# A change to a kernel

A Trainium2 kernel in Tile. Each change is traced through the code before it is run; then its result is given, and at the end why.

## The inputs

From the reference program:

~~~python
D_MODEL = 1024
BATCH = 1
SEQ = 1024
DEPTH = 2
MEM_LEN = 256
N_BRANCH = 4
BRANCH_W = 512
BLOCK_Q = 128
A_GROUPS = 4
A_CHUNK = 128
A_GW = BRANCH_W // A_GROUPS
B_HEADS = 8
B_KV = 2
B_GQ = B_HEADS // B_KV
B_HD = 64
CMP_LEN = 32
CMP_STRIDE = 16
SEL_LEN = 64
SEL_N = 8
WIN = 256
C_HEADS = 8
C_HD = 64
M_HEADS = 4
M_HD = BRANCH_W // M_HEADS
ROPE_THETA = 10000.0
EPS = 1e-6
NEG = -1e30
BIG = 1e9
IN_SIZES = (
    BRANCH_W, BRANCH_W, BRANCH_W,
    B_HEADS * B_HD, B_KV * B_HD, B_KV * B_HD, B_KV * B_HD,
    B_KV * B_HD, B_KV * B_HD, B_KV * B_HD, B_HEADS * 3, BRANCH_W,
    C_HEADS * C_HD, C_HEADS * C_HD, C_HEADS * C_HD, C_HEADS, BRANCH_W,
    M_HEADS * M_HD, BRANCH_W,
)
D_IN = int(sum(IN_SIZES))
IN_SPLITS = tuple(int(c) for c in np.cumsum(IN_SIZES)[:-1])
kernel_name = 'hybrid_gmlp_nsa_fox_mem_block'
_drawn_inputs = setup_inputs
def setup_inputs(seed: int = 0) -> dict:
    key = jax.random.key(seed)
    k = jax.random.split(key, 21)
    f32 = jnp.float32
    nrm = lambda kk, shape, sc: jax.random.normal(kk, shape, f32) * sc
    L, D = DEPTH, D_MODEL
    return {
        'x': nrm(k[0], (BATCH, SEQ, D), 1.0),
        'mem': nrm(k[1], (BATCH, MEM_LEN, D), 1.0),
        'w_in': nrm(k[2], (L, D, D_IN), D ** -0.5),
        'g_pre': 1.0 + nrm(k[3], (L, D), 0.02),
        'g_post': 1.0 + nrm(k[4], (L, D), 0.02),
        'g_mem': 1.0 + nrm(k[5], (L, D), 0.02),
        'w_mem_kv': nrm(k[6], (L, D, 2 * BRANCH_W), D ** -0.5),
        'a_ln_g': 1.0 + nrm(k[7], (L, BRANCH_W), 0.02),
        'a_ln_b': nrm(k[8], (L, BRANCH_W), 0.02),
        'a_ws': nrm(k[9], (L, A_GROUPS, A_CHUNK, A_CHUNK), A_CHUNK ** -0.5),
        'a_bs': 1.0 + nrm(k[10], (L, A_GROUPS, A_CHUNK), 0.1),
        'b_cmp_pos_k': nrm(k[11], (L, CMP_LEN, B_HD), 0.02),
        'b_cmp_w1_k': nrm(k[12], (L, CMP_LEN * B_HD, B_HD), (CMP_LEN * B_HD) ** -0.5),
        'b_cmp_w2_k': nrm(k[13], (L, B_HD, B_HD), B_HD ** -0.5),
        'b_cmp_pos_v': nrm(k[14], (L, CMP_LEN, B_HD), 0.02),
        'b_cmp_w1_v': nrm(k[15], (L, CMP_LEN * B_HD, B_HD), (CMP_LEN * B_HD) ** -0.5),
        'b_cmp_w2_v': nrm(k[16], (L, B_HD, B_HD), B_HD ** -0.5),
        'c_fbias': 2.0 + nrm(k[17], (L, C_HEADS), 0.5),
        'w_br': nrm(k[18], (L, N_BRANCH, BRANCH_W, D), BRANCH_W ** -0.5),
        'w_gate': nrm(k[19], (L, D, N_BRANCH, D), D ** -0.5),
        'w_o': nrm(k[20], (L, D, D), D ** -0.5),
    }
def setup_inputs(seed=0):
    import zlib
    import numpy as np
    out = dict(_drawn_inputs(seed))
    spreads = {}
    factors = {'g_mem': 8.0,
     'a_ln_g': 30.481,
     'a_ln_b': 32.847,
     'b_cmp_pos_k': 64.0,
     'b_cmp_pos_v': 42.43,
     'a_bs': 4.124,
     'b_cmp_w1_k': 6.227,
     'b_cmp_w2_k': 6.236,
     'c_fbias': 3.513}
    for name, (base, spread) in spreads.items():
        noise = np.random.default_rng([zlib.crc32(name.encode()), seed]).standard_normal(out[name].shape)
        drawn = base * np.exp(spread * noise) if base else spread * noise
        out[name] = jnp.asarray(drawn.astype(out[name].dtype))
    for name, factor in factors.items():
        out[name] = (out[name] * factor).astype(out[name].dtype)
    return out
~~~

## The kernel

This version passes the check below. Parts that the changes do not touch are left out, as marked.

~~~python
from bisect import bisect
import numpy as np
import concourse.bass as bass
import concourse.tile as tile
from concourse import mybir
import concourse._compat as _compat
def _warn_once_fixed(msg, *args, **kwargs):
    kwargs.pop("level", None)
_compat.warn_once_per_call_stack = _warn_once_fixed
_compat.log.warn_once_per_call_stack = _warn_once_fixed
bass.log.warn_once_per_call_stack = _warn_once_fixed
F32 = mybir.dt.float32
R32 = mybir.dt.float32r
AF = mybir.ActivationFunctionType
OP = mybir.AluOpType
AX = mybir.AxisListType
PSUM = bass.MemoryType.PSUM
DRAM = bass.MemoryType.DRAM
D = 1024
S = 1024
DEPTH = 2
MEM = 256
EPS = 1e-6
NEG = -1e30
BIG = 1e9
FAR = 3.0e38
OFF = dict(a_u=0, a_v=512, a_z=1024, b_q=1536, b_kc=2048, b_vc=2176, b_ks=2304, b_vs=2432,
           b_kw=2560, b_vw=2688, b_g=2816, b_z=2840, c_q=3352, c_k=3864, c_v=4376,
           c_f=4888, c_z=4896, m_q=5408, m_z=5920)
def weight_plan():
    r = np.arange
    plan = {}
    def cols(name, src, c):
        plan[name] = (src, "A", np.asarray(c))
    def wide(name, src, c):
        for half in range(2):
            plan[f"{name}_{half}"] = (src, f"B{half}", np.asarray(c))
# ... lines 38 to 73 left out
PLAN = weight_plan()
WIDX = {name: i for i, name in enumerate(PLAN)}
NW = len(PLAN)
# ... lines 77 to 79 left out
        src = {"in": w_in[l], "mem": w_mem[l], "gate": w_gate[l].reshape(D, 4 * D), "o": w_o[l]}
# ... lines 81 to 95 left out
def constants():
# ... lines 97 to 100 left out
    c = {"cos": np.tile(np.cos(ang), (4, 1)).astype(f), "sin": np.tile(np.sin(ang), (4, 1)).astype(f)}
# ... lines 102 to 138 left out
def order_slots(tc):
    from concourse.tile_scheduler_rust import get_on_chip_tiles_written_by_instruction as written
    first, last = {}, {}
    for ins in list(tc.nc.cur_bb.bb.instructions):
        for t in written(ins):
# ... lines 144 to 149 left out
            if prev is not None and prev is not ins:
                same = prev.engine == ins.engine
                cls = mybir.DependencyClass.NoSync if same else mybir.DependencyClass.Sync
                tc.add_manual_dep(ins, prev.name, mybir.DependencyInfo(cls, mybir.DependencyReason.DATA),
                                  reason="slots in program order")
STEP, SLACK = 4, 5.0
FILL = "u0 y6 y7 c0 y0 u1 w2 w3 m0 c1 b0 u2 w4 y1 m1 w5 c2 b1 u3 w6 w7 m2 y2 b2 c3 y3 m3 y4"
class Net:
    def __init__(self, tc, a, out, depth=DEPTH, dbg=None):
        self.tc, self.nc, self.a, self.out, self.depth = tc, tc.nc, a, out, depth
        self.dbg = dbg or {}
    def weight(self, name):
        nc = self.nc
        raw = self.pwr.tile([128, 1024], F32, name="wr")
        nc.sync.dma_start(raw, self.a["wt"][self.l, WIDX[name]])
        hi = self.pwh.tile([128, 1024], R32, name="wh")
        lo = self.pwl.tile([128, 1024], R32, name="wl")
        nc.scalar.activation(hi, raw, AF.Copy)
        n = 512 if name[:2] in ("mk", "mv") else 1024
        nc.gpsimd.tensor_sub(lo[:, :n], raw[:, :n], hi.bitcast(F32)[:, :n])
        if n < 1024:
            nc.vector.tensor_sub(lo[:, n:], raw[:, n:], hi.bitcast(F32)[:, n:])
        return hi, lo
    def a_form(self, name):
        hi, lo = self.weight(name)
        v = "p (k c) -> p k c"
        return hi.rearrange(v, c=128), lo.rearrange(v, c=128)
    def b_form(self, name):
        his, los = [], []
        for half in range(2):
            hi, lo = self.weight(f"{name}_{half}")
            his.append(hi.rearrange("p (k c) -> p k c", c=256))
            los.append(lo.rearrange("p (k c) -> p k c", c=256))
        return (lambda k: his[k // 4][:, k % 4, :]), (lambda k: los[k // 4][:, k % 4, :])
    def mm3(self, out, pairs):
        nc, n = self.nc, len(pairs)
        for k, (ah, al, bh, bl) in enumerate(pairs):
            ins = nc.tensor.matmul(out, ah, bh, start=k == 0, stop=False)
            if self.pace and k % self.pace[2] == 0:
                self.follow(ins)
            nc.tensor.matmul(out, ah, bl, start=False, stop=False)
            nc.tensor.matmul(out, al, bh, start=False, stop=k == n - 1)
    def mark(self, ins, weight):
        self.marks.append((ins.ins, (self.marks[-1][1] if self.marks else 0.0) + weight))
    def follow(self, ins):
        n, total, step, slack = self.pace
        self.pace = (n + 1, total, step, slack)
        at = self.marks[-1][1] * n / total - slack
        k = bisect([m[1] for m in self.marks], at) - 1
        if k >= 0:
            same = mybir.DependencyInfo(mybir.DependencyClass.NoSync, mybir.DependencyReason.DATA)
            self.tc.add_manual_dep(ins.ins, self.marks[k][0].name, same, reason="pace")
    def proj(self, w, c, rows=128):
        hi, lo = w
        pt = self.pj()
        self.mm3(pt[:rows], [(hi[:, k, :rows], lo[:, k, :rows], self.hh[c][:, k, :], self.hl[c][:, k, :]) for k in range(8)])
        return pt
    def proj_t(self, w, i):
        hi, lo = w
        c, t = divmod(i, 4)
        sl = slice(t * 128, t * 128 + 128)
        pt = self.pj()
        self.mm3(pt[:, :256], [(self.hh[c][:, k, sl], self.hl[c][:, k, sl], hi(k), lo(k)) for k in range(8)])
        return pt[:, :256]
    def st(self, name, dtype=F32):
        if self.early:
            self.turn += 1
            if self.turn % 3 and self.early is True:
                return self.ppp.tile([128, 512], dtype, name=name, tag="p")
        return self.pst.tile([128, 512], dtype, name=name, tag="st")
    def pj(self):
        self.bank += 1
        if self.early and self.bank % 5 in (1, 2, 4):
            return self.ps.tile([128, 512], F32, name="s")
        return self.ppj.tile([128, 512], F32, name="pj")
    def hot(self):
        return self.tc.high_priority(offset=1000000)
    def move(self, out, in_):
        f = lambda x: x.bitcast(F32) if x.dtype == R32 else x
        self.nc.sync.dma_start(f(out), f(in_))
    def split(self, hi, lo, src, scale=1.0, pool=False):
        nc = self.nc
        nc.scalar.activation(hi, src, AF.Copy, scale=scale)
        if scale == 1.0:
            (nc.gpsimd if pool else nc.vector).tensor_sub(lo, src, hi.bitcast(F32))
        else:
            nc.vector.scalar_tensor_tensor(lo, src, scale, hi.bitcast(F32), op0=OP.mult, op1=OP.subtract)
    def silu2(self, z, ps):
        nc = self.nc
        with self.hot():
            nc.scalar.activation(z, ps, AF.Tanh, scale=0.5)
            nc.vector.scalar_tensor_tensor(z, z, 1.0, ps, op0=OP.add, op1=OP.mult)
    def gelu2(self, out, ps, n):
        nc = self.nc
        t = self.st("ge")[:, :n]
        with self.hot():
            nc.scalar.activation(t, ps, AF.Square)
            nc.vector.scalar_tensor_tensor(t, t, 1.0 / 0.044715, ps, op0=OP.add, op1=OP.mult)
            nc.scalar.activation(t, t, AF.Tanh, scale=0.044715 * 0.7978845608028654)
            nc.vector.scalar_tensor_tensor(out, t, 1.0, ps, op0=OP.add, op1=OP.mult)
    def rstd(self, x, eps, act):
        nc = self.nc
        ms = self.psm.tile([128, 1], F32, name="ms")
        if act:
            ss = self.psm.tile([128, 2], F32, name="ss")
            for i in range(2):
                sq = self.pcs.tile([128, 512], F32, name="sq", tag=("co", "si")[i])
                nc.scalar.activation(sq, x[:, i * 512:(i + 1) * 512], AF.Square, accum_out=ss[:, i:i + 1])
            nc.vector.tensor_add(ms, ss[:, 0:1], ss[:, 1:2])
            nc.vector.tensor_scalar(ms, ms, 1.0 / 1024, eps, op0=OP.mult, op1=OP.add)
        else:
            st = self.psm.tile([128, 2, 6], F32, name="bns")
            for i in range(2):
                nc.vector.bn_stats(st[:, i, :], x[:, i * 512:(i + 1) * 512])
            mv = self.psm.tile([128, 2], F32, name="bna")
            nc.vector.bn_aggr(mv, st)
            nc.vector.tensor_mul(ms, mv[:, 0:1], mv[:, 0:1])
            nc.vector.scalar_tensor_tensor(ms, ms, eps, mv[:, 1:2], op0=OP.add, op1=OP.add)
        r = self.psm.tile([128, 1], F32, name="rstd")
        nc.gpsimd.tensor_tensor(r, ms, self.mhalf, op=OP.pow)
        return r
    def norm_t(self, src, g, n_t, tag, put):
        nc = self.nc
        gb = []
        for i in range(n_t):
            x = self.pvv.tile([128, 1024], F32, name="x", tag="slot")
            nc.sync.dma_start(x, src[i * 128:(i + 1) * 128, :])
            if i == 0:
                for q in range(2):
                    t = self.ptp.tile([128, 512], F32, name="gb", tag=tag)
                    nc.sync.dma_start(t, g[q * 512:q * 512 + 512].partition_broadcast(128))
                    gb.append(t)
            r = self.rstd(x, EPS, i % 2 == 1)
            for q in range(2):
                xq = x[:, q * 512:q * 512 + 512]
                nc.vector.scalar_tensor_tensor(xq, xq, r, gb[q], op0=OP.mult, op1=OP.mult)
                pt = self.ppt.tile([128, 4, 128], F32, name="pt")
                for k in range(4):
                    nc.tensor.transpose(pt[:, k, :], xq[:, k * 128:(k + 1) * 128], self.ident)
                hi, lo = put(i, q)
                self.split(hi, lo, pt)
    def layer(self, l):
        nc, tc, a = self.nc, self.tc, self.a
        self.l = l
        p = lambda n, b: tc.tile_pool(name=n, bufs=b, reuse_waits="tile")
        nb = self.bufs
        with p("qq", nb["qq"]) as self.pqq, p("cb", nb["cb"]) as self.pcb, p("cd", 2) as self.pcd, \
                p("pp", nb["pp"]) as self.ppp, p("yt", 2) as self.pyt, p("kk", nb["kk"]) as self.pkk, \
                p("vv", nb["vv"]) as self.pvv, p("tp", 2) as self.ptp:
            for st in self.stages:
                getattr(self, st)()
        if self.do_merge:
            self.merge()
    def prenorm(self):
        def put(i, q):
            c, t = divmod(i, 4)
            s = (slice(None), slice(q * 4, q * 4 + 4), slice(t * 128, t * 128 + 128))
            return self.hh[c][s], self.hl[c][s]
        self.hh = [self.phh.tile([128, 8, 512], R32, name=f"hh{c}") for c in range(2)]
        self.hl = [self.phh.tile([128, 8, 512], R32, name=f"hl{c}") for c in range(2)]
        with self.hot():
            self.norm_t(self.xsrc, self.a["g_pre"][self.l], 8, "pth", put)
    def logits(self):
        nc, a = self.nc, self.a
        raw = self.pwr.tile([128, 1024], F32, name="wr")
        nc.sync.dma_start(raw, a["wt"][self.l, WIDX["fg"]])
        raw = raw.rearrange("p (k c) -> p k c", c=128)
        w = self.pwh.tile([128, 1024], R32, name="wh").rearrange("p (k c) -> p k c", c=128)
        nc.scalar.activation(w[:, :, :64], raw[:, :, :64], AF.Copy)
        nc.gpsimd.tensor_sub(w[:, :, 64:], raw[:, :, :64], w[:, :, :64].bitcast(F32))
        fb = self.plc.tile([40, 1], F32, name="fb")
        nc.sync.dma_start(fb[32:40], a["fb"][self.l])
        self.sg = self.plc.tile([128, 8, 24], F32, name="sg")
        last = None
        for c in range(2):
            pq = self.pj()
            for k in range(8):
                nc.tensor.matmul(pq, w[:, k], self.hh[c][:, k, :], start=k == 0, stop=False)
                nc.tensor.matmul(pq, w[:, k], self.hl[c][:, k, :], start=False, stop=k == 7)
            ps = self.st("fp")
            with self.hot():
                nc.scalar.activation(ps[:64], pq[64:], AF.Copy)
                nc.vector.tensor_add(ps[:64], ps[:64], pq[:64])
            t, u, o = self.st("fg"), self.st("fu"), self.st("fo")
            f, m = t[32:40], u[32:40]
            with self.hot():
                nc.scalar.activation(t[0:24], ps[0:24], AF.Tanh, scale=0.5)
                nc.scalar.activation(f, ps[32:40], AF.Abs, bias=fb[32:40])
                nc.vector.tensor_scalar(m, ps[32:40], fb[32:40], 0.0, op0=OP.add, op1=OP.min)
            nc.scalar.activation(f, f, AF.Exp, scale=-1.0)
            self.log1p(f, f)
            nc.vector.tensor_sub(f, f, m)
            nc.vector.tensor_tensor_scan(o[32:40], f, f, 0.0 if last is None else last[32:40, 511:512],
                                         op0=OP.add, op1=OP.max)
            last = o
            nc.sync.dma_start(self.cneg[:, c * 512:(c + 1) * 512], o[32:40])
            pt = self.ppt.tile([128, 4, 128], F32, name="pt")
            for i in range(4):
                nc.tensor.transpose(pt[:, i, :24], t[0:24, i * 128:(i + 1) * 128], self.ident[0:24, 0:24])
            nc.vector.tensor_scalar(self.sg[:, c * 4:(c + 1) * 4, :], pt[:, :, :24], 0.5, 0.5, op0=OP.mult, op1=OP.add)
    def log1p(self, out, e):
        nc = self.nc
        u, inv = self.st("lp0")[32:40], self.st("lp1")[32:40]
        nc.vector.tensor_scalar_add(u, e, 1.0)
        nc.vector.scalar_tensor_tensor(e, u, 1.0, e, op0=OP.subtract, op1=OP.subtract)
        nc.scalar.activation(u, u, AF.Ln)
        nc.scalar.activation(inv, u, AF.Exp, scale=-1.0)
        nc.vector.tensor_mul(e, e, inv)
        nc.vector.tensor_sub(out, u, e)
    def scores(self, q, kd, kl, rows, i, k0, k1, bias, negm, l):
        nc = self.nc
        tq = slice(i * 128, i * 128 + 128)
        pieces, init, col = [], FAR, 0
        for b0 in range(k0, k1, 512):
            n = min(512, k1 - b0)
            ps = self.ps.tile([128, 512], F32, name="s")
            w = max(n, 256)
            self.mark(nc.tensor.matmul(ps[:, :w], q[:, tq], kd[:, b0:b0 + w], start=True, stop=False), 1 + n / 128)
            nc.tensor.matmul(ps[:, :w], q[rows, tq], kl[rows, b0:b0 + w], start=False, stop=True)
            p = self.ppp.tile([128, 512], F32, name="p")
            for off, m, ba in bias(b0, n):
                v = lambda x: x[:, off:off + m] if len(ba.shape) == 2 else x[:, off:off + m].rearrange("p (a b) -> p a b", b=64)
                nc.vector.tensor_tensor_reduce(v(p), v(ps), ba, scale=-1.0, scalar=init, op0=OP.add, op1=OP.min,
                                               accum_out=negm[:, col:col + 1])
                init, col = negm[:, col:col + 1], col + 1
            pieces.append((p, b0, n))
        for x, (p, b0, n) in enumerate(pieces):
            nc.scalar.activation(p[:, :n], p[:, :n], AF.Exp, bias=init, scale=-1.0, accum_out=l[:, x:x + 1])
        return pieces
    def turn_and_sum(self, o, items):
        nc = self.nc
        banks, used = [[]], 0
        for it in items:
            n = 128 * len(it["t"])
            if used + n > 512:
                banks.append([])
                used = 0
            banks[-1].append((used, it))
            used += n
        first = True
        for nb, bank in enumerate(banks):
            pt = self.ppt.tile([128, 4, 128], F32, name="pt").rearrange("p a b -> p (a b)")
            for off, it in bank:
                if "pre" in it:
                    it["pre"]()
                for x, (t, src) in enumerate(it["t"]):
                    nc.tensor.transpose(pt[:it.get("rows", 128), off + x * 128:off + x * 128 + 128], src, self.ident)
                n = off + 128 * len(it["t"])
            hi = self.ptp.tile([128, 512], R32, name="pth")
            lo = self.ptp.tile([128, 512], R32, name="ptl")
            n0 = 0
            if "rows" in bank[0][1]:
                n0 = 128 * len(bank[0][1]["t"])
                self.split(hi[:64, :n0], lo[:64, :n0], pt[:64, :n0])
            if n > n0:
                self.split(hi[:, n0:n], lo[:, n0:n], pt[:, n0:n])
            full = [z for z in bank if len(z[1]["t"]) == 2]
            part = [z for z in bank if len(z[1]["t"]) == 1]
            order = [(z, hi) for z in full] + [(z, w) for z in part for w in (hi, lo)] + [(z, lo) for z in full]
            for k, ((off, it), w) in enumerate(order):
                m, t0 = 128 * len(it["t"]), it["t"][0][0] * 128
                nc.tensor.matmul(o[:, t0:t0 + m], it["v"], w[:it.get("rows", 128), off:off + m], start=first,
                                 stop=nb == len(banks) - 1 and k == len(order) - 1)
                first = False
    def head_out(self, o, par, j, dst):
        nc = self.nc
        r, other = (slice(0, 64), slice(64, 128)) if par == 0 else (slice(64, 128), slice(0, 64))
        t = self.pyt.tile([128, 256], F32, name="yt")
        nc.scalar.activation(t[r], o[other, :256], AF.Copy)
        nc.vector.tensor_add(t[r], t[r], o[r, :256])
        nc.sync.dma_start(dst[r, j * 256:(j + 1) * 256], t[r])
    def scale(self, pcs, l, gate=(None, None)):
        nc = self.nc
        r = self.psm.tile([128, 2], F32, name="r")
        if len(pcs[0]) == len(pcs[1]) == 1:
            nc.vector.reciprocal(r, l[:, :, 0])
        elif len(pcs[0]) == 1:
            nc.vector.tensor_add(l[:, 1, 0:1], l[:, 1, 0:1], l[:, 1, 1:2])
            nc.vector.reciprocal(r, l[:, :, 0])
        else:
            nc.vector.tensor_add(r, l[:, :, 0], l[:, :, 1])
            nc.vector.reciprocal(r, r)
        for x in range(2):
            for t, b0, n in pcs[x]:
                if gate[x] is None:
                    nc.vector.tensor_scalar_mul(t[:, :n], t[:, :n], r[:, x:x + 1])
                else:
                    nc.vector.tensor_scalar(t[:, :n], t[:, :n], r[:, x:x + 1], gate[x], op0=OP.mult, op1=OP.mult)
    def put_values(self, name, h0):
        w = self.b_form(name)
        for i in range(8):
            self.value_tile(w, i, h0)
    def value_tile(self, w, i, h0):
        ps = self.proj_t(w, i)
        t = self.st("vs", R32).rearrange("p (h d) -> p h d", d=128)
        with self.hot():
            self.split(t[:, :, 0:64], t[:, :, 64:128], ps.rearrange("p (a b) -> p a b", b=64))
        self.move(self.vd[h0:h0 + 4, :, i, :].rearrange("h p d -> p h d"), t)
    def get(self, pool, src, name):
        t = pool.tile([128, 1024], R32, name=name, tag="slot")
        self.move(t, src)
        return t
    def get_v(self, h):
        return self.get(self.pvv, self.vd[h].rearrange("p b d -> p (b d)"), "v").rearrange("p (b d) -> p b d", d=128)
    def get_twice(self, src):
        t = self.pkk.tile([128, 1024], R32, name="kd", tag="slot")
        for r in (0, 64):
            self.move(t[r:r + 64], src)
        return t
    def fox(self):
        self.put_values("cv1", 4)
        self.fox_proj(0)
        self.early = False
        self.compress()
        for p in range(4):
            self.fox_pair(p)
            if p < 3:
                self.fox_proj(p + 1)
# ... lines 468 to 488 left out
    def fox_pair(self, p):
        nc = self.nc
        kl = self.get(self.pkk, self.kld[p], "kl")
        for x in range(2):
# ... lines 493 to 497 left out
            for c in range(2):
                t = self.pcb.tile([128, 512], F32, name="cb", tag="slot")
# ... lines 500 to 504 left out
    def fox_unit(self, q, kd, kl, rows, v, cb, j, par, dst):
        nc = self.nc
        l = self.psm.tile([128, 2, 2], F32, name="l")
        nm = self.psm.tile([128, 2, 4], F32, name="nm")
        pcs = []
        for x in range(2):
            i = 2 * j + x
            cd = self.pcd.tile([128, 128], F32, name="cd")
            nc.gpsimd.tensor_add(cd, cb[i // 4][:, (i % 4) * 128:(i % 4) * 128 + 128], self.tri)
            def bias(b0, n, i=i, cd=cd):
                c, out = b0 // 512, []
                m = min(n, i * 128 - b0)
                if m > 0:
                    out.append((0, m, cb[c][:, :m]))
                if b0 + n == (i + 1) * 128:
                    out.append((n - 128, 128, cd))
                return out
            pcs.append(self.scores(q, kd, kl, rows, i, 0, (i + 1) * 128, bias, nm[:, x], l[:, x]))
        self.scale(pcs, l)
        o = self.po.tile([128, 512], F32, name="o")
        blk = lambda x, b: pcs[x][b // 4][0][:, (b % 4) * 128:(b % 4) * 128 + 128]
        items = [dict(t=[(x, blk(x, b)) for x in range(2)], v=v[:, b, :]) for b in range(2 * j + 1)]
        items.insert(max(2 * j, 1), dict(t=[(1, blk(1, 2 * j + 1))], v=v[:, 2 * j + 1, :]))
        self.turn_and_sum(o, items)
        self.head_out(o, par, j, dst)
    def rope_pair(self, name, c, rows=128):
        nc = self.nc
# ... lines 532 to 534 left out
        co, si = (self.pcs.tile([128, 512], F32, name=n, tag=n)[:rows] for n in ("co", "si"))
        nc.sync.dma_start(co, self.a["cos"][:rows, cs])
        nc.sync.dma_start(si, self.a["sin"][:rows, cs])
        p1 = self.proj(self.rw[0], c)
        a, d = self.st("ra"), self.st("rd")
        with self.hot():
            nc.vector.tensor_mul(a[:rows], p1[:rows], co)
            nc.vector.tensor_mul(d[:rows], p1[:rows], si)
        p2 = self.proj(self.rw[1], c)
        b = self.st("rb")
# ... lines 545 to 552 left out
    def cmp_proj(self):
        tiles = [[self.pkk.tile([128, 1024], R32, name=n, tag="slot") for n in ("ch", "cl")] for _ in range(2)]
# ... lines 555 to 587 left out
    def nsa(self):
        kl = [self.get(self.pkk, self.rk[1, s].rearrange("g f t -> (g f) t"), "kl") for s in range(2)]
        for g in range(2):
            self.nsa_group(g, kl)
    def compress(self):
        nc, a, l = self.nc, self.a, self.l
        self.kcm = self.plc.tile([128, 2, 128], R32, name="kcm")
        nc.gpsimd.memset(self.kcm.bitcast(F32)[:, :, 64:], 0.0)
        self.vcm = self.plc.tile([64, 2, 128], R32, name="vcm")
        lo64, hi64 = slice(0, 64), slice(64, 128)
        for kind, src in (("k", self.kcd), ("v", self.vcd)):
            raw = self.pkk.tile([128, 1024], F32, name="w1r", tag="slot")
# ... lines 600 to 602 left out
            for x in range(2):
                t = self.pvv.tile([128, 8, 128], R32, name="w1", tag="slot")
# ... lines 605 to 607 left out
            pos = self.ps1.tile([128, 16], F32, name="pos")
            nc.sync.dma_start(pos, a["pos" + kind][l])
            w2 = self.ps1.tile([64, 64], F32, name="w2")
            nc.sync.dma_start(w2, a["w2" + kind][l])
            nc.gpsimd.tensor_mul(rv, rv, pos[:, :, None].to_broadcast([128, 16, 64]))
            tmp = self.ppp.tile([128, 512], F32, name="ctmp", tag="p")
# ... lines 614 to 616 left out
            pb = self.po.tile([128, 512], F32, name="o")
            nc.tensor.matmul(pb[:64, 0:1], red, self.ones[:, 0:1], start=True, stop=True)
            bias = self.ps1.tile([64, 1], F32, name="cbias")
            nc.vector.tensor_copy(bias, pb[:64, 0:1])
            ph = self.ps.tile([128, 512], F32, name="s")
            ph = ph[:, :256]
            st = []
            for q in range(2):
                z = self.pkk.tile([128, 1040], R32, name="cst", tag="slot")
# ... lines 626 to 638 left out
            if kind == "k":
                pk = self.po.tile([128, 512], F32, name="o")
# ... lines 641 to 647 left out
            else:
                for g in range(2):
                    pv = self.po.tile([128, 512], F32, name="o")
                    nc.tensor.matmul(pv[:64, :64], u[:, g * 64:g * 64 + 64], w2, start=True, stop=True)
                    self.split(self.vcm[:, g, 0:64], self.vcm[:, g, 64:128], pv[:64, :64], 0.5)
    def nsa_group(self, g, kl):
        nc = self.nc
        rows = slice(g * 64, g * 64 + 64)
        get_q = lambda h: self.get(self.pqq, self.rq[g * 4 + h].rearrange("y d t -> (y d) t"), "q")
        pc = []
        cmask = self.ppp.tile([128, 512], F32, name="cmask", tag="p")
        nc.sync.dma_start(cmask, self.a["cmask"])
        cmask = cmask.rearrange("p (i c) -> p i c", c=64)
        tmp = self.ppp.tile([128, 8, 64], F32, name="isum", tag="p")
        isum, t = tmp[:, 0:4], tmp[:, 4:8]
        for h in range(4):
            q = get_q(h)
            p = self.pcb.tile([128, 8, 64], F32, name="pc", tag="slot")
            lc = self.psm.tile([128, 8], F32, name="cl")
            gate = self.sg[:, :, (g * 4 + h) * 3]
            for half in range(2):
                hs = slice(half * 4, half * 4 + 4)
                ps = self.ps.tile([128, 4, 128], F32, name="s")
# ... lines 671 to 675 left out
                m = self.psm.tile([128, 4], F32, name="cm")
# ... lines 677 to 699 left out
    def select(self, sm):
        nc = self.nc
        ch = self.ppp.tile([128, 512], F32, name="choose", tag="p")
        nc.sync.dma_start(ch[:, :384], self.a["choose"])
        tmp = self.ppp.tile([128, 512], F32, name="ge", tag="p")
# ... lines 705 to 719 left out
        self.selb = self.psb.tile([128, 4, 16], F32, name="selb")
        nc.vector.tensor_scalar(self.selb, rank, 7.5, NEG, op0=OP.is_gt, op1=OP.mult)
    def nsa_unit(self, g, h, j, q, kd, kl, rows, v, pc, dst):
        nc = self.nc
        l = self.psm.tile([128, 2, 2, 2], F32, name="l4")
        nm = self.psm.tile([128, 2, 2, 4], F32, name="nm4")
        sel, win = [], []
        for x in range(2):
            i = 2 * j + x
            def bias(b0, n, i=i):
                out = []
                m = min(n, i * 128 - b0)
                if m > 0:
                    s = self.selb[:, i - 4, b0 // 64:(b0 + m) // 64] if i >= 4 else self.zero16[:, :m // 64]
                    out.append((0, m, s[:, :, None].to_broadcast([128, m // 64, 64])))
                if b0 + n == (i + 1) * 128:
                    out.append((n - 128, 128, self.tri))
                return out
            sel.append(self.scores(q, kd[0], kl[0], rows, i, 0, (i + 1) * 128, bias, nm[:, 0, x], l[:, 0, x]))
            k0 = max(0, i - 2) * 128
            wb = lambda b0, n, i=i: [(0, n, self.win[:, 384 - n:384])]
            win.append(self.scores(q, kd[1], kl[1], rows, i, k0, (i + 1) * 128, wb, nm[:, 1, x], l[:, 1, x]))
        hd = (4 * g + h) * 3
        gate = lambda b: [self.sg[:, 2 * j + x, hd + 1 + b:hd + 2 + b] for x in range(2)]
        self.scale(sel, l[:, 0], gate(0))
        o = self.po.tile([128, 512], F32, name="o")
        def blk(pcs, x, b):
            for t, b0, n in pcs[x]:
                if b0 <= b * 128 < b0 + n:
                    return t[:, b * 128 - b0:b * 128 - b0 + 128]
        it = lambda pcs, s, b, xs: dict(t=[(x, blk(pcs, x, b)) for x in xs], v=v[s][:, b, :])
        items = [dict(t=[(x, pc[:, 2 * j + x, :]) for x in range(2)], v=self.vcm[:, g, :], rows=64)]
        items += [it(sel, 0, b, (0, 1)) for b in range(2 * j + 1)] + [it(sel, 0, 2 * j + 1, (1,))]
        first = len(items)
        if j:
            items += [it(win, 1, 2 * j - 2, (0,)), it(win, 1, 2 * j - 1, (0, 1)),
                      it(win, 1, 2 * j + 1, (1,)), it(win, 1, 2 * j, (0, 1))]
        else:
            items += [it(win, 1, 1, (1,)), it(win, 1, 0, (0, 1))]
        items[first]["pre"] = lambda: self.scale(win, l[:, 1], gate(1))
        self.turn_and_sum(o, items)
        self.head_out(o, h % 2, j, dst)
    def gmlp_w(self):
        nc, a, l = self.nc, self.a, self.l
        f3 = lambda x: x.rearrange("p (g t) -> p g t", t=128)
        wr = self.st("wsr")
        nc.sync.dma_start(wr, a["ws"][l])
        nc.gpsimd.tensor_mul(f3(wr), f3(wr), self.keep[:, None, :].to_broadcast([128, 4, 128]))
        wsh = self.ppp.tile([128, 512], R32, name="wsh", tag="p")
        wsl = self.ppp.tile([128, 512], R32, name="wsl", tag="p")
        self.split(wsh, wsl, wr)
        lng = self.plc.tile([128, 4], F32, name="lng")
        lnb = self.plc.tile([128, 4], F32, name="lnb")
        nc.sync.dma_start(lng, a["lng"][l])
        nc.sync.dma_start(lnb, a["lnb"][l])
        ab = self.ppp.tile([128, 512], F32, name="ab", tag="p")
        nc.sync.dma_start(ab, a["bs"][l].partition_broadcast(128))
        self.gm = wsh, wsl, ab, lng, lnb
    def gmlp_sums(self):
        nc = self.nc
        wsh, wsl, ab, _, lnb = self.gm
        ps = self.ps.tile([128, 512], F32, name="s")
        nc.tensor.matmul(ps, self.ones_r, wsh, start=True, stop=False)
        nc.tensor.matmul(ps, self.ones_r, wsl, start=False, stop=True)
        for g in range(4):
            gs = slice(g * 128, g * 128 + 128)
            nc.vector.scalar_tensor_tensor(ab[:, gs], ps[:, gs], lnb[:, g:g + 1], ab[:, gs], op0=OP.mult, op1=OP.add)
    def gmlp_v0(self):
        w = self.b_form("av0")
        for i in range(8):
            t = self.st("gv")
            self.gelu2(t[:, :256], self.proj_t(w, i), 256)
            self.nc.sync.dma_start(self.gvd[i], t[:, :256])
# ... lines 793 to 813 left out
    def gmlp_mix(self, i, x):
        nc = self.nc
        wsh, wsl, ab, lng, _ = self.gm
        st = self.psm.tile([128, 6], F32, name="bns1")
        mv = self.psm.tile([128, 2], F32, name="bna1")
        nc.vector.bn_stats(st, x)
        nc.vector.bn_aggr(mv, st)
        r = self.psm.tile([128, 1], F32, name="rstd1")
# ... lines 822 to 824 left out
        hi = self.ppp.tile([128, 512], R32, name="xh", tag="p")
        lo = self.ppp.tile([128, 512], R32, name="xl", tag="p")
        self.split(hi, lo, x)
        ps = self.ps.tile([128, 512], F32, name="s")
# ... lines 829 to 835 left out
    def gmlp_u(self, g):
        nc = self.nc
        wu, wz = self.a_form(f"au{g}"), self.a_form(f"az{g}")
        for c in range(2):
            cs = slice(c * 512, c * 512 + 512)
            s, u, z = self.st("sv"), self.st("u"), self.st("z")
            nc.sync.dma_start(s, self.sd[g, :, cs])
            self.gelu2(u, self.proj(wu, c), 512)
            nc.gpsimd.tensor_mul(u, u, s)
            self.silu2(z, self.proj(wz, c))
            nc.vector.scalar_tensor_tensor(u, u, 0.5, z, op0=OP.mult, op1=OP.mult)
            nc.sync.dma_start(self.y[0][g, :, cs], u)
    def mem_kv(self):
        nc, a, l = self.nc, self.a, self.l
        mt = [[self.pkk.tile([128, 4, 256], R32, name="mt", tag="slot") for _ in range(2)] for _ in range(2)]
        def put(i, q):
            s = (slice(None), slice(None), slice(i * 128, i * 128 + 128))
            return mt[0][q][s], mt[1][q][s]
        with self.hot():
            self.norm_t(a["mem"], a["g_mem"][l], 2, "ptl", put)
        m = lambda y, k: mt[y][k // 4][:, k % 4, :]
        for h in range(4):
            hi, lo = self.a_form(f"mk{h}")
# ... lines 859 to 861 left out
            with self.hot():
                self.split(t[:, :256], t[:, 256:], ps[:, :256])
            self.move(self.mkd[h], t)
        for n in range(2):
            hi, lo = self.b_form(f"mv{n}")
            for i in range(2):
                ps = self.pj()
                sl = slice(i * 128, i * 128 + 128)
                self.mm3(ps[:, :256], [(m(0, k)[:, sl], m(1, k)[:, sl], hi(k), lo(k)) for k in range(8)])
                t = self.st("mv", R32)
                with self.hot():
                    self.split(t[:, :256], t[:, 256:], ps[:, :256])
                for x in range(2):
                    v = t.rearrange("p (y h d) -> p y h d", y=2, h=2)[:, :, x, :]
                    self.move(self.mvd[2 * n + x, :, i], v)
    def mem_proj(self, h):
        wq = self.a_form(f"mq{h}")
        for c in range(2):
            th, tl = self.st("qh", R32), self.st("ql", R32)
            ps = self.proj(wq, c)
            with self.hot():
                self.split(th, tl, ps)
            for y, t in enumerate((th, tl)):
                self.move(self.mqd[h, c, :, y, :], t)
    def mem_unit(self, h, c):
# ... lines 887 to 889 left out
        if c == 0:
            t = self.pkk.tile([128, 1024], R32, name="mkv", tag="slot")
# ... lines 892 to 895 left out
        mk, mv = self.mkv
        pcs, l4 = [], self.psm.tile([128, 4], F32, name="ml")
        mx = self.psm.tile([128, 4], F32, name="mm")
        for b in range(2):
            ps = self.ps.tile([128, 512], F32, name="s")
# ... lines 901 to 906 left out
            p = self.ppp.tile([128, 512], F32, name="p")
            for x in range(2):
                xs = slice(x * 256, x * 256 + 256)
                nc.scalar.activation(p[:, xs], ps[:, xs], AF.Exp, scale=sc, bias=m[:, x:x + 1],
                                     accum_out=l4[:, 2 * b + x:2 * b + x + 1])
            pcs.append(p)
        nc.vector.reciprocal(l4, l4)
        for b in range(2):
# ... lines 915 to 917 left out
        o = self.po.tile([128, 512], F32, name="o")
        prs = []
        for i in range(2):
            pt = self.ppt.tile([128, 4, 128], F32, name="pt").rearrange("p a b -> p (a b)")
            for t in range(4):
                k0 = (t % 2) * 256 + i * 128
                nc.tensor.transpose(pt[:, t * 128:t * 128 + 128], pcs[t // 2][:, k0:k0 + 128], self.ident)
            hi = self.ptp.tile([128, 512], R32, name="pth")
            lo = self.ptp.tile([128, 512], R32, name="ptl")
            self.split(hi, lo, pt)
            prs.append((mv[:, i, 0], mv[:, i, 1], hi, lo))
        self.mm3(o, prs)
        for x in range(2):
            t = self.pyt.tile([128, 256], F32, name="mo", tag="yt")
            nc.scalar.activation(t, o[:, x * 256:x * 256 + 256], AF.Copy)
            nc.sync.dma_start(self.od[3][h, :, c * 512 + x * 256:c * 512 + x * 256 + 256], t)
    def gate_out(self, n, name, p):
        nc = self.nc
        w = self.a_form(f"{name}{p}")
        for c in range(2):
            cs = slice(c * 512, c * 512 + 512)
            z, o = self.st("z"), self.st("oo")
            nc.sync.dma_start(o, self.od[n][p, :, cs])
            self.silu2(z, self.proj(w, c))
            nc.gpsimd.tensor_mul(z, z, o)
            nc.sync.dma_start(self.y[n][p, :, cs], z)
    def gate_early(self, n, e):
        w = self.a_form(f"g{n}{e}")
        for c in range(2):
            t = self.st("th")
            with self.hot():
                self.nc.scalar.activation(t, self.proj(w, c), AF.Tanh, scale=0.5)
            k = len(self.ready)
            self.ready[n, e, c] = k
            self.nc.sync.dma_start(self.thd[k], t)
    def between(self):
        while self.todo and self.step >= self.todo[0][0]:
            self.todo.pop(0)[1]()
        self.step += 1
    def branches(self):
        self.todo, self.step, self.marks, self.pace = [], 0, [], None
        self.early, self.turn, self.bank = "banks", 0, 0
# ... lines 960 to 989 left out
    def merge(self):
        nc, tc, a, l = self.nc, self.tc, self.a, self.l
        p = lambda n, b: tc.tile_pool(name=n, bufs=b, reuse_waits="tile")
        with p("yh", 5) as self.pyh:
            with p("acc", 1) as pacc:
                self.acc = [pacc.tile([128, 8, 512], F32, name=f"acc{c}") for c in range(2)]
                for n in (0, 2, 3, 1):
                    self.add_branch(n)
            gp = self.pyh.tile([128, 1024], F32, name="gp", tag="yh")
# ... lines 999 to 1002 left out
    def add_branch(self, n):
        yy = [self.get_y(n, c) for c in range(2)]
        for cs in ((0, 1),) if n != 1 else ((0,), (1,)):
            for e in range(8):
                if n == 0 and e == 3:
                    self.gate_out(1, "bz", 3)
                wg = None if (n, e, 0) in self.ready else self.a_form(f"g{n}{e}")
                if e % 2 == 0:
                    wu = [z.rearrange("p (e w c) -> p e w c", e=2, w=4) for z in self.weight(f"u{n}{e // 2}")]
                for c in cs:
                    self.gated(n, e, c, wg, [z[:, e % 2] for z in wu], yy[c])
    def get_y(self, n, c):
        nc = self.nc
        hi = self.pyh.tile([128, 4, 512], R32, name="yh", tag="yh")
        lo = self.pyh.tile([128, 4, 512], R32, name="yl", tag="yh")
        for w in range(4):
            t = self.st("yf")
            nc.sync.dma_start(t, self.y[n][w, :, c * 512:c * 512 + 512])
            self.split(hi[:, w, :], lo[:, w, :], t, 0.5)
        return hi, lo
    def gated(self, n, e, c, wg, wu, y):
# ... lines 1024 to 1029 left out
        up = self.ps.tile([128, 512], F32, name="s")
        self.mm3(up, [(wu[0][:, w, :], wu[1][:, w, :], y[0][:, w, :], y[1][:, w, :]) for w in range(4)])
        dst = self.acc[c][:, e, :]
# ... lines 1033 to 1037 left out
        if n == 1:
            if e == 0:
                self.mh = getattr(self, "mh", {})
                self.mh[c] = [self.phh.tile([128, 8, 512], R32, name=f"m{x}{c}", tag=f"{x}{c}") for x in ("hh", "hl")]
# ... lines 1042 to 1047 left out
    def out_proj(self, c, gp):
        nc = self.nc
        hi, lo = self.mh[c]
        ot = [self.pyh.tile([128, 2, 1024], F32, name="ot", tag="yh") for _ in range(2)]
        ss = [self.psm.tile([128, 4], F32, name="oss") for _ in range(4)]
# ... lines 1053 to 1062 left out
        for i in range(4):
            t0 = c * 512 + i * 128
            ms = self.psm.tile([128, 1], F32, name="oms")
            r = self.psm.tile([128, 1], F32, name="ors")
            with self.hot():
                nc.vector.reduce_sum(ms, ss[i], axis=AX.X)
                nc.vector.tensor_scalar(ms, ms, 1.0 / D, 4 * EPS, op0=OP.mult, op1=OP.add)
                nc.gpsimd.tensor_tensor(r, ms, self.mhalf, op=OP.pow)
            for x in range(2):
                xs = slice(x * 512, x * 512 + 512)
                xr = self.st("xr")
                nc.sync.dma_start(xr, self.xsrc[t0:t0 + 128, xs])
                with self.hot():
                    nc.vector.scalar_tensor_tensor(xr, ot[i // 2][:, i % 2, xs], r, xr, op0=OP.mult, op1=OP.add)
                    nc.sync.dma_start(self.xdst[t0:t0 + 128, xs], xr)
    def build(self, stages=("branches",), merge=True, **bufs):
        tc, nc, a = self.tc, self.nc, self.a
        self.stages, self.do_merge = stages, merge
        self.bufs = dict(kk=5, qq=2, vv=3, pp=13, cb=4, st=6, wr=2, wh=3, wl=3)
        self.bufs.update(bufs)
        nb = self.bufs
        from contextlib import ExitStack
        with ExitStack() as st:
            pool = lambda name, bufs, **k: st.enter_context(tc.tile_pool(name=name, bufs=bufs, **k))
# ... lines 1087 to 1092 left out
            self.phh = pool("hh", 1)
            self.pwr = pool("wr", nb["wr"])
            self.pwh = pool("wh", nb["wh"])
            self.pwl = pool("wl", nb["wl"])
            self.pst = pool("st", nb["st"])
            self.pcs = pool("cs", 1)
            self.ppj = pool("pj", 2, space=PSUM)
# ... lines 1100 to 1102 left out
            self.mhalf = self.pc.tile([128, 1], F32, name="mhalf")
            nc.vector.memset(self.mhalf, -0.5)
            self.ones_r = self.pc.tile([128, 128], R32, name="ones_r")
            self.ones = self.ones_r.bitcast(F32)
            nc.vector.memset(self.ones, 1.0)
            self.zero16 = self.pc.tile([128, 16], F32, name="zero16")
            nc.vector.memset(self.zero16, 0.0)
            for n in ("ident", "tri", "keep", "win", "anyc"):
                setattr(self, n, self.pc.tile(list(a[n].shape), F32, name=n))
            with self.hot():
                self.load("ident")
            dram = lambda n, *s: self.pdr.tile(list(s), F32, name=n)
# ... lines 1115 to 1139 left out
    def load(self, *names):
        for n in names:
            self.nc.sync.dma_start(getattr(self, n), self.a[n])
    def finish(self):
        pass
_OUTS = [((1, 1024, 1024), "float32")]
def kernel(**inputs):
    import concourse.bacc as bacc
    from concourse.bass_utils import run_bass_kernel_spmd
    nc = bacc.Bacc("TRN2", target_bir_lowering=False, num_devices=1)
    arrays = lay_inputs({k: np.asarray(v) for k, v in inputs.items()})
    aps = {k: nc.dram_tensor(k, v.shape, mybir.dt.from_np(v.dtype), kind="ExternalInput").ap() for k, v in arrays.items()}
    out = nc.dram_tensor("out_0_dram", (S, D), F32, kind="ExternalOutput").ap()
    with tile.TileContext(nc, schedule_with_timeline_sim=True) as tc:
        Net(tc, aps, out).build()
    r = run_bass_kernel_spmd(nc, [arrays], core_ids=[0])
    return r.results[0]["out_0_dram"].reshape(1, S, D)
~~~

## The check

Each version is built for the chip and then run in the instruction-level simulator with its race detector on. The run must end, and the outputs must be finite and agree with the reference within bounds. A version can fail by a data race, a semaphore race, a deadlock, NaN or inf, wrong values, a read of memory that it has not written, or a refusal by the build. The simulator fills memory that was never written with NaN and refuses most reads of bytes that still belong to an earlier tile. Tile gives a tile its slot at its first write; tiles of one tag take their slots in the order in which the code first writes them, while other ready work may be reordered; a deadlock over slots is found when the kernel is built.

## Change 1, to the kernel above

~~~diff
--- before.py
+++ after.py
@@ -268,21 +268,18 @@
         r = self.psm.tile([128, 1], F32, name="rstd")
         nc.gpsimd.tensor_tensor(r, ms, self.mhalf, op=OP.pow)
         return r
-    def norm_t(self, src, g, n_t, tag, put):
-        nc = self.nc
-        gb = []
+    def norm_t(self, src, g, n_t, put):
+        nc = self.nc
         for i in range(n_t):
             x = self.pvv.tile([128, 1024], F32, name="x", tag="slot")
             nc.sync.dma_start(x, src[i * 128:(i + 1) * 128, :])
             if i == 0:
-                for q in range(2):
-                    t = self.ptp.tile([128, 512], F32, name="gb", tag=tag)
-                    nc.sync.dma_start(t, g[q * 512:q * 512 + 512].partition_broadcast(128))
-                    gb.append(t)
+                gb = self.ptp.tile([128, 2, 512], F32, name="gb", tag="pt2")
+                nc.sync.dma_start(gb, g.rearrange("(q c) -> q c", q=2).partition_broadcast(128))
             r = self.rstd(x, EPS, i % 2 == 1)
             for q in range(2):
                 xq = x[:, q * 512:q * 512 + 512]
-                nc.vector.scalar_tensor_tensor(xq, xq, r, gb[q], op0=OP.mult, op1=OP.mult)
+                nc.vector.scalar_tensor_tensor(xq, xq, r, gb[:, q], op0=OP.mult, op1=OP.mult)
                 pt = self.ppt.tile([128, 4, 128], F32, name="pt")
                 for k in range(4):
                     nc.tensor.transpose(pt[:, k, :], xq[:, k * 128:(k + 1) * 128], self.ident)
@@ -308,7 +305,7 @@
         self.hh = [self.phh.tile([128, 8, 512], R32, name=f"hh{c}") for c in range(2)]
         self.hl = [self.phh.tile([128, 8, 512], R32, name=f"hl{c}") for c in range(2)]
         with self.hot():
-            self.norm_t(self.xsrc, self.a["g_pre"][self.l], 8, "pth", put)
+            self.norm_t(self.xsrc, self.a["g_pre"][self.l], 8, put)
     def logits(self):
         nc, a = self.nc, self.a
         raw = self.pwr.tile([128, 1024], F32, name="wr")
@@ -395,29 +392,27 @@
                 for x, (t, src) in enumerate(it["t"]):
                     nc.tensor.transpose(pt[:it.get("rows", 128), off + x * 128:off + x * 128 + 128], src, self.ident)
                 n = off + 128 * len(it["t"])
-            hi = self.ptp.tile([128, 512], R32, name="pth")
-            lo = self.ptp.tile([128, 512], R32, name="ptl")
+            w = self.ptp.tile([128, 2, 512], R32, name="pt2")
             n0 = 0
             if "rows" in bank[0][1]:
                 n0 = 128 * len(bank[0][1]["t"])
-                self.split(hi[:64, :n0], lo[:64, :n0], pt[:64, :n0])
+                self.split(w[:64, 0, :n0], w[:64, 1, :n0], pt[:64, :n0])
             if n > n0:
-                self.split(hi[:, n0:n], lo[:, n0:n], pt[:, n0:n])
-            full = [z for z in bank if len(z[1]["t"]) == 2]
-            part = [z for z in bank if len(z[1]["t"]) == 1]
-            order = [(z, hi) for z in full] + [(z, w) for z in part for w in (hi, lo)] + [(z, lo) for z in full]
-            for k, ((off, it), w) in enumerate(order):
+                self.split(w[:, 0, n0:n], w[:, 1, n0:n], pt[:, n0:n])
+            for k, (off, it) in enumerate(bank):
                 m, t0 = 128 * len(it["t"]), it["t"][0][0] * 128
-                nc.tensor.matmul(o[:, t0:t0 + m], it["v"], w[:it.get("rows", 128), off:off + m], start=first,
-                                 stop=nb == len(banks) - 1 and k == len(order) - 1)
+                nc.tensor.matmul(o[:, :, t0:t0 + m], it["v"], w[:it.get("rows", 128), :, off:off + m], start=first,
+                                 stop=nb == len(banks) - 1 and k == len(bank) - 1)
                 first = False
     def head_out(self, o, par, j, dst):
         nc = self.nc
         r, other = (slice(0, 64), slice(64, 128)) if par == 0 else (slice(64, 128), slice(0, 64))
-        t = self.pyt.tile([128, 256], F32, name="yt")
-        nc.scalar.activation(t[r], o[other, :256], AF.Copy)
-        nc.vector.tensor_add(t[r], t[r], o[r, :256])
-        nc.sync.dma_start(dst[r, j * 256:(j + 1) * 256], t[r])
+        t = self.pyt.tile([128, 2, 256], F32, name="yt")
+        nc.scalar.activation(t, o, AF.Copy)
+        nc.gpsimd.tensor_add(t[:, 0], t[:, 0], t[:, 1])
+        nc.scalar.activation(t[r, 1], t[other, 0], AF.Copy)
+        nc.gpsimd.tensor_add(t[r, 0], t[r, 0], t[r, 1])
+        nc.sync.dma_start(dst[r, j * 256:(j + 1) * 256], t[r, 0])
     def scale(self, pcs, l, gate=(None, None)):
         nc = self.nc
         r = self.psm.tile([128, 2], F32, name="r")
@@ -521,7 +516,7 @@
                 return out
             pcs.append(self.scores(q, kd, kl, rows, i, 0, (i + 1) * 128, bias, nm[:, x], l[:, x]))
         self.scale(pcs, l)
-        o = self.po.tile([128, 512], F32, name="o")
+        o = self.po.tile([128, 2, 256], F32, name="o")
         blk = lambda x, b: pcs[x][b // 4][0][:, (b % 4) * 128:(b % 4) * 128 + 128]
         items = [dict(t=[(x, blk(x, b)) for x in range(2)], v=v[:, b, :]) for b in range(2 * j + 1)]
         items.insert(max(2 * j, 1), dict(t=[(1, blk(1, 2 * j + 1))], v=v[:, 2 * j + 1, :]))
@@ -742,7 +737,7 @@
         hd = (4 * g + h) * 3
         gate = lambda b: [self.sg[:, 2 * j + x, hd + 1 + b:hd + 2 + b] for x in range(2)]
         self.scale(sel, l[:, 0], gate(0))
-        o = self.po.tile([128, 512], F32, name="o")
+        o = self.po.tile([128, 2, 256], F32, name="o")
         def blk(pcs, x, b):
             for t, b0, n in pcs[x]:
                 if b0 <= b * 128 < b0 + n:
@@ -852,7 +847,7 @@
             s = (slice(None), slice(None), slice(i * 128, i * 128 + 128))
             return mt[0][q][s], mt[1][q][s]
         with self.hot():
-            self.norm_t(a["mem"], a["g_mem"][l], 2, "ptl", put)
+            self.norm_t(a["mem"], a["g_mem"][l], 2, put)
         m = lambda y, k: mt[y][k // 4][:, k % 4, :]
         for h in range(4):
             hi, lo = self.a_form(f"mk{h}")
@@ -922,10 +917,9 @@
             for t in range(4):
                 k0 = (t % 2) * 256 + i * 128
                 nc.tensor.transpose(pt[:, t * 128:t * 128 + 128], pcs[t // 2][:, k0:k0 + 128], self.ident)
-            hi = self.ptp.tile([128, 512], R32, name="pth")
-            lo = self.ptp.tile([128, 512], R32, name="ptl")
-            self.split(hi, lo, pt)
-            prs.append((mv[:, i, 0], mv[:, i, 1], hi, lo))
+            w = self.ptp.tile([128, 2, 512], R32, name="pt2")
+            self.split(w[:, 0], w[:, 1], pt)
+            prs.append((mv[:, i, 0], mv[:, i, 1], w[:, 0], w[:, 1]))
         self.mm3(o, prs)
         for x in range(2):
             t = self.pyt.tile([128, 256], F32, name="mo", tag="yt")
@@ -1078,7 +1072,7 @@
     def build(self, stages=("branches",), merge=True, **bufs):
         tc, nc, a = self.tc, self.nc, self.a
         self.stages, self.do_merge = stages, merge
-        self.bufs = dict(kk=5, qq=2, vv=3, pp=13, cb=4, st=6, wr=2, wh=3, wl=3)
+        self.bufs = dict(kk=5, qq=2, vv=3, pp=12, cb=4, st=6, wr=2, wh=3, wl=3)
         self.bufs.update(bufs)
         nb = self.bufs
         from contextlib import ExitStack
~~~

### Trace

1. Hunks in diff order.
- `norm_t`: drops `tag`. `gb` becomes one `[128, 2, 512]` F32 tile, tag `pt2`, filled by one broadcast DMA and read as `gb[:, q]`.
- `prenorm`: call without the tag.
- `turn_and_sum`: `hi`/`lo` become one `w` `[128, 2, 512]` R32, `pt2`. One matmul per item into `o[:, :, t0:t0+m]`.
- `head_out`: `yt` becomes `[128, 2, 256]`, with two ScalarE copies and two GpSimd adds.
- `fox_unit`, `nsa_unit`: `o` becomes `[128, 2, 256]`.
- `mem_kv`: call without the tag.
- `mem_unit`: `w` pair in `pt2`.
- `build`: `pp` 13 to 12.

2. The `gb` load. `g` is a 1-D row of 1024, since the old code sliced `g[q * 512:q * 512 + 512]`. `g.rearrange("(q c) -> q c", q=2)` gives [2, 512] with steps 512 and 1, and the broadcast puts a step-0 dimension of 128 in front: [128, 2, 512], the shape of the tile. Element (p, q, c) is g[512q + c]. `gb[:, q]` is [128, 512], matching `xq`. The destination takes its partitions from dim 0 and names each element once; a source may repeat. That the broadcast helper takes a 2-D pattern is not printed; it is a small residual doubt.

3. Can `gb` starve tag `pt2`? Pool `tp` has 2 slots. The old prenorm took both `pth` slots, and the old memory norm both `ptl` slots. Now each norm holds one of two, so even the two together fit. Nothing inside `norm_t` takes another `ptp` tile. The last read is at i=7, q=1 (i=1, q=1 for memory), after which the slot is released.

4. Space. `tp`: before, two tags × 2 slots × 2048 B = 8192 B; now one tag × 2 × 4096 B = 8192 B. This needs `name="pt2"` to act as the tag, as `name="pth"` did beside `tag="pth"`. `yt`: 2 × 1024 B becomes 2 × 2048 B, +2048 B; the `mo` tile shares the tag and fits. `pp`: one 2048 B slot fewer. The net is 0 B. An unprinted use of `pth` or `ptl` would add bytes; the left-out lines do not show whether one exists.

5. Which bytes of `w` are written before the matmuls? Fox, j=0: items are b=0 with both x (off 0, 256 columns) and b=1 with x=1 (off 256, 128 columns). n=384, n0=0, so `split(w[:, 0, 0:384], w[:, 1, 0:384], ...)`. The matmuls read `w[:128, :, 0:256]` and `w[:128, :, 256:384]`, all written. NSA bank 0: the first item has rows=64 and n0=256; the split writes `w[:64, :, 0:256]`, and the matmul reads just those rows through `w[:it.get("rows", 128), ...]`. The second item starts at 256 with full rows. Later banks start with an item without rows, so n0=0. No unwritten column is read.

6. Matmul shapes. Moving `[K, 2, m]`, output `[128, 2, m]`, m 128 or 256, so N is 256 or 512. `o` is 2 × 256 × 4 = 2048 B, one bank, which the Trainium skill's PSUM page gives as the limit of one matmul output. With m=128 the output has two runs 1024 B apart; the skill calls such a pattern slower and says that a strided output sets bits only on its own columns. Stationary `it["v"]` is `[128, 128]`, or `[64, 128]` for `vcm`, as before. Both halves of `w` come out of `split` in R32.

7. Does the single `start` leave a column with a stale bit or no data? Fox first item at any j: b=0 with two x, t0=0, m=256, so it writes all 512 columns of `o`. The insertion index is `max(2*j, 1)`, so the one-x item is never first. In NSA the first item is `pc` with both x, again 512 columns. The remaining items add where the bit is set. At j=3 fox has 7 full items and one partial: 15 blocks over four banks; the partial sits at index 6, and a full item ends the group with `stop`. `first` is cleared after the first matmul and survives the bank loop. NSA j=0 ends on `it(win, 1, 0, (0, 1))`, and j>0 on another full item.

8. Same sum? Output rows 0-63 hold v-high products and 64-127 v-low products. Column half 0 takes `w` high and half 1 `w` low. The old code accumulated `hi` and `lo` into the same 256 columns. The result needs four terms: (rows r, other) × (half 0, 1). `head_out` copies all of `o`, adds half 1 into half 0 on all 128 partitions, moves `t[other, 0]` to `t[r, 1]`, then adds `t[r, 1]` into `t[r, 0]`. All four terms occur once; for par=1, r is 64-127 and `other` 0-63, symmetric. Only rounding order changes.

9. Ordering and legality in `head_out`. GpSimd cannot touch PSUM; both adds take `t`, which is SBUF. ScalarE's first copy reads PSUM, and the second shifts by 64 partitions from start 0 or 64 within SBUF. The second copy overwrites `t[r, 1]`, which the first add reads; Tile records both that WAR and the RAW on `t[other, 0]`, so ScalarE waits for GpSimd's completion. The second add waits for ScalarE. The two Pool instructions are thus separated by a completed wait, which covers the skill's warning that consecutive Pool instructions are no barrier between cores. The DMA waits for the second add. The store reads `t[r, 0]`, `[64, 256]`, which matches `dst[r, j*256:(j+1)*256]`.

10. `mem_unit`: i=0 and i=1 each take one `pt2` tile, both live until `self.mm3(o, prs)`. Two are needed and two exist, and their first writes do not need a third. `w[:, 0]` and `w[:, 1]` are `[128, 512]`, matching the `[128, 512]` `o`, which keeps its shape under tag `o`; both shapes are one bank.

11. Does `pp=12` close a slot cycle? Largest printed unit, NSA j=3: select scores x=0 (896 keys) 2 tiles, x=1 (1024) 2 tiles, window scores 1 + 1, so 6 live until `turn_and_sum`. Fox j=3 needs 4. The gMLP tiles `wsh`, `wsl`, `ab` may persist: 9. `xh`/`xl` belong to `gmlp_mix`. `nsa_group` holds `cmask` and `isum`, and `select` at least `choose` and `ge`, before units: with gMLP's three, 7 plus unprinted ones. The interleaving in `branches` is left out, so 12 is not proved; the printed peaks stay below it.

12. Weighing. No certain fault was found. The remaining risks are the hidden liveness of tag `p` at 12 slots, a hidden `ptp` user, and the 2-D broadcast. The riskiest new access is the second ScalarE copy over `t[r, 1]` after GpSimd's read; it is closed by its dependence on `nc.gpsimd.tensor_add(t[:, 0], t[:, 0], t[:, 1])`. The forecast is that the version passes.

Verdict before the run: it passes the check (chance of passing: 84 in 100).

### Result

The version passed the check.

## Why change 1 passed

A near version was refused by the build:

~~~text
ValueError: Not enough space for pool "tp" with 8 kb per partition, max_allocated=0 in MemoryType.SB. There was 6.46875 kb per partition left
  Pool allocated at kernel.py:295
  line 1149, in kernel: Net(tc, aps, out).build()
  line 1080, in build: with ExitStack() as st:
~~~

From that version to this one:

~~~diff
--- before.py
+++ after.py
@@ -411,7 +411,6 @@
         nc.scalar.activation(t, o, AF.Copy)
         nc.gpsimd.tensor_add(t[:, 0], t[:, 0], t[:, 1])
-        u = self.pyt.tile([128, 2, 256], F32, name="yu", tag="yt")[:, 0]
-        nc.vector.tensor_copy(u[r], t[other, 0])
-        nc.gpsimd.tensor_add(t[r, 0], t[r, 0], u[r])
+        nc.scalar.activation(t[r, 1], t[other, 0], AF.Copy)
+        nc.gpsimd.tensor_add(t[r, 0], t[r, 0], t[r, 1])
         nc.sync.dma_start(dst[r, j * 256:(j + 1) * 256], t[r, 0])
     def scale(self, pcs, l, gate=(None, None)):
@@ -1074,5 +1073,5 @@
         tc, nc, a = self.tc, self.nc, self.a
         self.stages, self.do_merge = stages, merge
-        self.bufs = dict(kk=5, qq=2, vv=3, pp=13, cb=4, st=6, wr=2, wh=3, wl=3)
+        self.bufs = dict(kk=5, qq=2, vv=3, pp=12, cb=4, st=6, wr=2, wh=3, wl=3)
         self.bufs.update(bufs)
         nb = self.bufs
~~~

The tightest place is SBUF space for the pools opened in `layer`. `yt` goes from `[128, 256]` to `[128, 2, 256]` F32 in two slots: 2 × 1024 B more. `tp` stays at 8192 B: before, two tags × 2 slots × 2048 B; now one tag × 2 slots × 4096 B. `pp=12` removes one 2048 B slot opened before `tp`, so the sum is unchanged.

The near version had `pp=13` and was refused: `tp` needs 8 kb and 6.46875 kb were left. Its extra `yu` tile has the same shape and `tag="yt"`, so it shares slots and adds no bytes. Only the `pp` count explains the refusal: 6.46875 + 2 = 8.46875 kb, which holds 8 with 0.46875 spare. The kernel before the change had `pp=13` with a 2048 B `yt`, which also leaves 8.46875. The rule comes from the message and the code: each pool must fit in what earlier pools leave.

The arithmetic also holds. The first item of each group writes all 512 columns of `o`, and `head_out` adds both column halves and both row halves once. The ScalarE copy into `t[r, 1]` stands between the two Pool adds and waits for the first. The pass shows that 12 `p` slots build without a slot cycle.

On a chip. No chip run of this version is shown, and a pass in the simulator leaves that open.

The trace in hindsight. Step 4 decided it: +2048 B in `yt`, −2048 B in `pp`, `tp` unchanged at 8192 B; the near version's message confirms the balance. Recounted: 7 full items and one partial over four banks at j=3, and 6 live `p` tiles in `nsa_unit`, both hold. Step 11 rested on left-out lines of `branches`, `select` and `gmlp_mix`; the result settles that 12 slots suffice to build. It also settles the broadcast of the two-dimensional `g` (step 2), and step 4's doubt about an unprinted `pth` or `ptl` user as far as space goes. Step 9's core ordering on silicon is closed by the dependence through ScalarE, not by the simulator pass.

To carry over. When a tile is widened in a kernel whose SBUF is nearly full, multiply the growth by the slots of its tag and find the bytes given back in a pool opened no later than the one that must still fit. An extra tile of equal shape under the same tag costs no space.
